# A change to a kernel

A Trainium2 kernel in raw Bass. Each change is traced through the code before it is run; then its result is given, and at the end why.

## The inputs

From the reference program:

~~~python
D_MODEL = 1024
BATCH = 1
SEQ = 128
DEPTH = 1
DEC_BATCH = 1
DEC_SEQ = 128
PAST_LEN = 128
GRID_W = 64
EPS = 1e-6
SSM_WIDTH = D_MODEL // 2
SSM_GROUP = 16
SSM_GROUPS = SSM_WIDTH // SSM_GROUP
SSM_STATE = 64
MLA_HEADS = 8
QK_NOPE = 64
QK_ROPE = 32
V_DIM = 64
Q_RANK = 384
KV_RANK = 256
MLA_WIDTH = MLA_HEADS * V_DIM
MIX_WIDTH = SSM_WIDTH + MLA_WIDTH
IN_WIDTH = SSM_WIDTH + Q_RANK + KV_RANK + QK_ROPE
IN_SPLITS = (SSM_WIDTH, SSM_WIDTH + Q_RANK, SSM_WIDTH + Q_RANK + KV_RANK)
ROPE_BASE = 10000.0
Q_BLOCK = 128
N_KEYS = 128
N_EXPERTS = N_KEYS * N_KEYS
PEER_HEADS = 8
PEER_TOPK = 16
KEY_DIM = 128
TOKEN_BLOCK = 128
kernel_name = "hymba_s5_mla_peer_prefix_dit"
F32 = jnp.float32
~~~

The reference program's inputs, by name, type and shape:

~~~text
x_prompt: float32 [1, 128, 1024]
x_sample: float32 [1, 128, 1024]
c: float32 [1, 1024]
cache_ckv: float32 [1, 1, 128, 256]
cache_krope: float32 [1, 1, 128, 32]
state_ssm: float32 [1, 1, 2, 2, 32, 64]
c_ctx: float32 [1024]
w_mod: float32 [1, 1024, 6144]
b_mod: float32 [1, 6144]
norm1: float32 [1, 1024]
w_in: float32 [1, 1024, 1184]
ssm_lam_re: float32 [1, 2, 32, 64]
ssm_lam_im: float32 [1, 2, 32, 64]
ssm_log_dt: float32 [1, 2, 32]
ssm_b_re: float32 [1, 2, 32, 64, 16]
ssm_b_im: float32 [1, 2, 32, 64, 16]
ssm_c_re: float32 [1, 2, 32, 16, 64]
ssm_c_im: float32 [1, 2, 32, 16, 64]
ssm_d: float32 [1, 512]
w_glu: float32 [1, 512, 512]
q_norm: float32 [1, 384]
w_uq: float32 [1, 384, 768]
kv_norm: float32 [1, 256]
w_uk: float32 [1, 256, 512]
w_uv: float32 [1, 256, 512]
w_out: float32 [1, 1024, 1024]
norm2: float32 [1, 1024]
w_query: float32 [1, 1024, 2048]
sub_keys: float32 [1, 8, 2, 128, 128]
u_table: float32 [1, 16384, 1024]
v_table: float32 [1, 16384, 1024]
final_norm: float32 [1024]
~~~

## The kernel

This version passes the check below. Parts that the changes do not touch are left out, as marked.

~~~python
import math
from contextlib import ExitStack
import numpy as np
import concourse.bass as bass
from concourse import mybir
F32 = mybir.dt.float32
U32 = mybir.dt.uint32
ALU = mybir.AluOpType
ACT = mybir.ActivationFunctionType
AX = mybir.AxisListType
P = 128
G = 2
D = 1024
KD = D // P
EPS = 1e-6
# ... lines 16 to 18 left out
DT = 2 * TILES
# ... lines 20 to 25 left out
QKV = QR + ROPE + KVR
# ... lines 27 to 29 left out
PH, TOPK, NKEYS = 8, 16, 128
HI = PH * 2
PICKS = PH * TOPK
BATCH = 4
NB = PICKS // BATCH
# ... lines 35 to 44 left out
LOW = -3.0e38
TWO_PI = 6.283185
LATE, LATE2, SPARE = 16, 17, 18
RING = 4096
PAGES = [(f"mod0.{k}", (0, 1, 2, 3, 4, 5, 0, 1)[k]) for k in range(8)]
PAGES += [("in_u.0", 2), ("in_u.1", 3), ("qkv.0", 4), ("qkv.1", 5), ("qkv.2", 0), ("mod1.0", 1), ("uq", 6), ("ukv", 7)]
PAGES += [(f"mod1.{k}", 1 + k % 3) for k in range(1, 8)] + [("glu", 3), ("out0.1", 1)]
PAGES += [("mod2a.0", 15), ("out1.1", 14), ("out0.0", 2), ("mod2a.1", 8), ("out1.0", 13), ("mod2a.2", 9), ("mod2a.3", 15), ("query0.0", 8), ("query0.1", 9)]
PAGES += [(f"mod2b.{i}", (15, 3)[i % 2]) for i in range(4)]
PAGES += [("query1.0", LATE2), ("query1.1", LATE), ("query2.0", 1), ("query2.1", 14), ("query3.0", 8), ("query3.1", 9)]
ORDER = {name: n for n, (name, _) in enumerate(PAGES)}
SCORED = [0, 0, 1, 2, 4, 5, 3, 6, 7]
BY_TANH = [28, 29, 30, 31]
CUBE, ROOT = 0.044715, math.sqrt(2.0 / math.pi)
FIRST_SEARCH = [15, 16, 17, 18, 20, 21, 22, 24, 25, 27]
SEARCH = {2: (54, 1), 3: (77, 2)} | {u: (32 * u - 30, 2) for u in range(4, 8)}
def row_plan():
    free = [SPARE, 15, 3, 4, 5, 2, 13]
    arriving = {11: 0, 45: 15, 54: 6, 55: 7, 86: 1, 87: 14, 92: 8}
    rows, before, uses, queue = [], [], [], [(p, None) for p in free]
    count = {}
    for pick in range(PICKS * G):
        if pick in arriving:
            queue.insert(0, (arriving[pick], None))
# ... lines 69 to 75 left out
        if pick not in ADDED and (page_ != 15 or pick >= 45):
# ... lines 77 to 83 left out
def bank_plan():
    order = [("mq0", 5), ("xT_0_0", 6), ("xT_0_1", 7), ("xT_1_0", 0), ("xT_1_1", 1), ("mcol", 4), ("W_0_0", 2), ("W_0_1", 3),
             ("W_1_0", 5), ("W_1_1", 4), ("u_0", 6), ("u_1", 7), ("u_2", 2), ("u_3", 3),
             ("W_2_0", 4), ("W_2_1", 5), ("cq_0", 6), ("kv_0", 7), ("W_3_0", 2), ("W_3_1", 3), ("mq1", 3), ("K", 4)]
    five = [1, 2, 6, 7, 0]
# ... lines 89 to 97 stand in the diff
             "row_g1_1_0", "row_g1_1_1", "qry_0_2", "h2T_1_0", "sc_0_2", "h2T_1_1", "back_1_0", "back_1_1",
             "qry_1_0", "sc_1_0", "qry_1_1", "sc_1_1", "qry_0_3", "sc_0_3", "qry_1_2", "sc_1_2", "qry_1_3", "sc_1_3",
             "row_g2_0_0", "row_g2_0_1", "row_g2_1_0", "row_g2_1_1"]
    order += [(n, four[i % 4]) for i, n in enumerate(names)]
    order += [(f"acc_{g}_{h}", 2 * g + h) for g in range(G) for h in range(2)]
    plan, uses = {}, [0] * 8
    for name, bank in order:
# ... lines 105 to 110 left out
def layer(nc, x_prompt, x_sample, consts_in, powers_in, w_mod01, w_mod2, b_mod, w_in_u, w_in_qkv, bmat, cmat,
# ... lines 112 to 115 left out
    ROW, ROW_BEFORE, ROW_USE = row_plan()
    with ExitStack() as ctx:
        def sb(name, shape, dt=F32):
            return ctx.enter_context(nc.sbuf_tensor(name, shape, dt))
        def sem(name):
            return ctx.enter_context(nc.semaphore(name))
# ... lines 122 to 128 left out
        mem = sb("mem", [P, MEM])
        late = sb("late", [P, 6176])
        yb = sb("yb", [P, 2048])
        spare_page = sb("spare_page", [P, PAGE])
        x = sb("x", [P, G, D])
        h = sb("h", [P, G, D])
        hT = sb("hT", [P, KD, G * P])
        mixT = hT
        modrow = sb("modrow", [P, 3, 512])
        brow = sb("brow", [P, 512])
        scol = sb("scol", [P, KD, 32])
        krope = sb("krope", [P, 3, ROPE])
        cqT1 = sb("cqT1", [P, QR])
        ones0 = sb("ones0", [P, 2 * SL])
# ... lines 143 to 149 stand in the diff
            cut[name] = consts[:, at:at + n]
            at += n
        ccol = cut["ccol"].rearrange("p (k g) -> p k g", k=KD)
# ... lines 153 to 159 left out
        def part(n):
            o[0] += n
            return small[:, o[0] - n:o[0]]
        msx, rstd = part(2), part(2)
        ms_a, rstd_a = part(4), part(4)
        ms_2, rstd_2 = part(2), part(2)
        ms_f, rstd_f = part(2), part(2)
        rad4 = part(DT)
        hlast = part(2 * DT)
        pair_sel = part(4)
        acol, bcol = part(G * KD).rearrange("p (g k) -> p g k", g=G), part(G * KD).rearrange("p (g k) -> p g k", g=G)
        mx, nb, rs, rr = part(8), part(8), part(8), part(8)
        dots, gel, wts = part(SLOTS), part(SLOTS), part(SLOTS)
        krt = part(2 * ROPE).rearrange("p (i a d) -> p i a d", i=2, a=1)
        ssum, rsum = part(2), part(2)
# ... lines 175 to 180 stand in the diff
            o[0] += n
            return mem[:, o[0] - n:o[0]]
        tops = part(64).rearrange("p (i n) -> p i n", i=4)
        topi = part(64).bitcast(U32).rearrange("p (i n) -> p i n", i=4)
        topf = part(64).rearrange("p (i n) -> p i n", i=4)
        best = part(UP).rearrange("p (a n) -> p a n", a=2)
        pos = part(UP).bitcast(U32).rearrange("p (a n) -> p a n", a=2)
        halves = part(2 * UP).bitcast(U32).rearrange("p (a r n) -> p a r n", a=2, r=2)
        halvesf, numbers = (part(2 * UP).rearrange("p (a r n) -> p a r n", a=2, r=2) for _ in range(2))
        def page(n):
            if n == SPARE:
                return spare_page[:, :]
            if n >= LATE:
                return late[:, PAGE * (n - LATE):PAGE * (n - LATE) + PAGE]
# ... lines 195 to 219 left out
        qryT = yb[:, 0:512].rearrange("p (i n) -> p i n", i=4)
# ... lines 221 to 229 left out
        class Attention:
            def __init__(self, g):
# ... lines 232 to 236 left out
                turned = far if g else late
# ... lines 238 to 254 left out
        tmpB = [late[:, 1024:2048], yb[:, 512:1536]]
# ... lines 256 to 258 left out
        keys_sb = page(10).rearrange("p (i n) -> p i n", i=HI)
# ... lines 260 to 269 left out
        filled = [sem(f"bank{b}_filled") for b in range(8)]
        emptied = [sem(f"bank{b}_emptied") for b in range(8)]
        landed = {p: sem(f"page{p}_landed") for p in (0, 1, 2, 3, 4, 5, 6, 7, 8, 9, 13, 14, 15, LATE, LATE2)}
        uq_tail_in = sem("uq_tail_in")
        mod_used = sem("mod_used")
        consts_here, powers_in_, x_in, b_in, c_in, brow_in, late_in = (
            sem(n) for n in ("consts_here", "powers_here", "x_in", "b_in", "c_in", "brow_in", "late_in"))
        kvb_in, keys_in, fn_in, cache_in = (sem(n) for n in ("kvb_in", "keys_in", "fn_in", "cache_in"))
        act_step, dve_step, pool_step, pool_set = sem("act_step"), sem("dve_step"), sem("pool_step"), sem("pool_set")
        silu_ready, dt_ready, lrp_ready, mag_ready, arg_ready, sine_ready, coef_used = (
            sem(n) for n in ("silu_ready", "dt_ready", "lrp_ready", "mag_ready", "arg_ready", "sine_ready", "coef_used"))
        angle_ready, tab_ready, xpow_ready, x0_ready, lag0_ready, ypow_ready = (
            sem(n) for n in ("angle_ready", "tab_ready", "xpow_ready", "x0_ready", "lag0_ready", "ypow_ready"))
        sqx_ready, rstdx_ready, xn_ready = sem("sqx_ready"), sem("rstdx_ready"), sem("xn_ready")
        cols_ready = sem("cols_ready")
        sqa_ready, rstda_ready, latent_ready, ckv_ready, krope_ready = (
            sem(n) for n in ("sqa_ready", "rstda_ready", "latent_ready", "ckv_ready", "krope_ready"))
        rad4_ready, dec_ready, bu_ready, bu_used, prod_ready, v_ready, g_ready, qd_ready, qp_ready, last_ready = (
            sem(n) for n in ("rad4_ready", "dec_ready", "bu_ready", "bu_used", "prod_ready", "v_ready", "g_ready",
                             "qd_ready", "qp_ready", "last_ready"))
        sum_ready, out_used, cols2_ready, rootd_ready = (sem(n) for n in ("sum_ready", "out_used", "cols2_ready", "rootd_ready"))
        qkv_used, first_ready = sem("qkv_used"), sem("first_ready")
        ut_in, toep_in = ([sem(f"{n}_in{c}") for c in range(NC)] for n in ("ut", "toep"))
        y_ready, ysb_ready, ysh_ready, y_read, yg_ready, ygh_ready, ssm_ready = (
            sem(n) for n in ("y_ready", "ysb_ready", "ysh_ready", "y_read", "yg_ready", "ygh_ready", "ssm_ready"))
        q_ready, k_ready, nb_ready, exp_ready, rr_ready, probs_ready = (
            sem(n) for n in ("q_ready", "k_ready", "nb_ready", "exp_ready", "rr_ready", "probs_ready"))
        g1_ready, sq2_ready, rstd2_ready, h2_ready, g2_ready = (
            sem(n) for n in ("g1_ready", "sq2_ready", "rstd2_ready", "h2_ready", "g2_ready"))
        scores_ready, best_ready, gexp_ready, idx_ready, gates_ready = (
            sem(n) for n in ("scores_ready", "best_ready", "gexp_ready", "idx_ready", "gates_ready"))
        row_landed = {p: sem(f"row{p}_landed") for p in sorted(set(ROW))}
        dots_ready, gel_ready, wts_ready, diag_ready, row_free, row_added = (
# ... lines 303 to 308 stand in the diff
        def wait_filled(eng, name):
            b, n = plan[name]
            eng.wait_ge(filled[b], n)
# ... lines 312 to 316 left out
        def page_at(name):
            return PAGES[ORDER[name]][1]
# ... lines 319 to 326 left out
        MOD = [f"mod0.{k}" for k in range(8)] + [f"mod1.{k}" for k in range(8)] + [f"mod2{s}.{i}" for s in "ab" for i in range(4)]
        SRC = {f"mod{q}.{k}": w_mod01[q, k] for q in range(2) for k in range(KD)}
        SRC |= {f"mod2{s}.{i}": w_mod2["ab".index(s), i] for s in "ab" for i in range(4)}
# ... lines 330 to 338 left out
        def _(sp):
            def wait_used(name):
                if name in MOD:
                    sp.wait_ge(mod_used, MOD.index(name) + 1)
                else:
                    wait_filled(sp, LAST_USE[name])
            def load(name):
                n, at_ = ORDER[name], page_at(name)
                prior = [p for p, where in PAGES[:n] if where == at_]
                if prior:
                    wait_used(prior[-1])
                src = SRC[name]
                sp.dma_start(page(at_)[:, 0:src.shape[1]], src).then_inc(landed[at_], 16)
# ... lines 352 to 385 left out
            load("uq")
            sp.dma_start(page(0)[:, 1344:1728], w_uq[:, 1920:2304]).then_inc(uq_tail_in, 16)
            load("ukv")
            inputs_to_chunks(3)
            for n in range(ORDER["mod1.1"], ORDER["mod1.4"]):
                load(PAGES[n][0])
            for c in range(NC):
                kernel_windows(c)
                load(f"mod1.{4 + c}")
            load("glu")
            load("out0.1")
            sp.wait_ge(last_ready, 2 * NC)
            load("mod2a.0")
            sp.wait_ge(y_ready, 2)
            load("out1.1")
            load("out0.0")
            sp.wait_ge(y_ready, NC)
            for n in range(ORDER["mod2a.1"], ORDER["mod2b.0"]):
                load(PAGES[n][0])
            sp.dma_start(page(10), keys).then_inc(keys_in, 16)
            wait_filled(sp, "at0")
            sp.dma_start(att[1].ckvn[:, 0, :], cache_ckv).then_inc(cache_in, 16)
            load("mod2b.0")
            load("mod2b.1")
            load("query1.0")
            load("mod2b.2")
            sp.wait_ge(sq2_ready, 1)
            load("query1.1")
            load("mod2b.3")
            for n in range(ORDER["query2.0"], len(PAGES)):
                load(PAGES[n][0])
            sp.wait_ge(best_ready, 8)
            sp.dma_start(fnb, final_norm.to_broadcast([P, D])).then_inc(fn_in, 16)
            for g, y in enumerate((y_prompt, y_sample)):
# ... lines 420 to 425 left out
        def _(pe):
# ... lines 427 to 433 left out
            def arrived(name):
                at_ = page_at(name)
                pe.wait_ge(landed[at_], 16 * sum(where == at_ for _, where in PAGES[:ORDER[name] + 1]))
# ... lines 437 to 441 left out
            def quad_step(q, k):
# ... lines 443 to 449 left out
                if k < KD - 1:
                    mm.then_inc(mod_used, 1)
                else:
                    finish(mm, name)
                    wait_filled(pe, name)
                    pe.sem_inc(mod_used, 1)
# ... lines 456 to 461 left out
            def pair_step(s, i):
                name, j0 = f"mq2{s}", 2 * "ab".index(s)
                out = start(name) if i == 0 else bank(name)
                arrived(f"mod2{s}.{i}")
                w = weight(f"mod2{s}.{i}", 512, 4)
                if i == 3 and s == "b":
                    pair_bias(out, j0)
                for k in range(2):
                    for j in range(2):
                        at_ = 64 * k + 32 * j
                        mm = pe.matmul(out[at_:at_ + 32, :], scol[:, 2 * i + k, :], w[:, 2 * k + j, :],
                                       start=i == 0, stop=i == 3, tile_position=(0, at_))
                if i < 3:
                    mm.then_inc(mod_used, 1)
                else:
                    finish(mm, name)
                    wait_filled(pe, name)
                    pe.sem_inc(mod_used, 1)
                if i == 0 and s == "a":
                    pair_bias(out, j0)
# ... lines 482 to 575 left out
            def latents(g, ks):
                if ks[0] == 0:
                    start(f"cq_{g}")
                    start(f"kv_{g}")
                out, out2_ = bank(f"cq_{g}"), bank(f"kv_{g}")
                for k in ks:
                    arrived(f"qkv.{k // 3}")
                    w = page(page_at(f"qkv.{k // 3}"))[:, QKV * (k % 3):QKV * (k % 3) + QKV]
                    mm = pe.matmul(out[:, 0:QR + ROPE], hT[:, k, P * g:P * g + P], w[:, 0:QR + ROPE], start=k == 0, stop=k == KD - 1)
                    if k == KD - 1:
                        finish(mm, f"cq_{g}")
                    mm = pe.matmul(out2_[:, 0:KVR], hT[:, k, P * g:P * g + P], w[:, QR + ROPE:QKV], start=k == 0, stop=k == KD - 1)
                    if k == KD - 1:
                        finish(mm, f"kv_{g}")
                    elif g and k % 3 == 2:
                        mm.then_inc(qkv_used, 1)
# ... lines 592 to 659 left out
            def gate_projection(g, ks):
                arrived("glu")
                w, out = weight("glu", SSM, 4), bank(f"glu{g}") if ks[0] else start(f"glu{g}")
                for k in ks:
                    for c in range(NC):
                        mm = pe.matmul(out[:, P * c:P * c + P], w[:, k, P * c:P * c + P], yT[:, k, g, :],
                                       start=k == 0 and c == 0, stop=k == 3 and c == NC - 1)
                if ks[-1] == 3:
                    finish(mm, f"glu{g}")
            def out_projection(g, half, ks, first=False, last=False):
                name = f"mix_{g}_{half}"
                out = start(name) if first else bank(name)
                for i, k in enumerate(ks):
                    arrived(f"out{half}.{k // 4}")
                    mixed = ygh[:, 1, k, :] if g and k < 4 else mixT[:, k, P * g:P * g + P]
                    mm = pe.matmul(out, mixed, weight(f"out{half}.{k // 4}", 512, 4)[:, k % 4, :],
                                   start=first and i == 0, stop=last and i == len(ks) - 1)
                if last:
                    finish(mm, name)
                elif g and ks[-1] == 3:
                    mm.then_inc(out_used, 1)
            def columns_turned():
                wait_emptied(pe, "mq1")
                transposes("mcs", [modrow[:, 1, P * q:P * q + P] for q in range(4)])
                wait_emptied(pe, "mq2a")
# ... lines 685 to 692 left out
            def turned_back(g, q):
                wait_emptied(pe, f"h2T_{g}_{q}")
                transposes(f"back_{g}_{q}", [hT[:, k, P * g:P * g + P] for k in range(4 * q, 4 * q + 4)])
# ... lines 696 to 710 left out
            def first_queries():
                name = "qry_0_0a"
                out = start(name)
                for q in range(2):
                    wait_emptied(pe, f"h2T_0_{q}")
                    arrived(f"query0.{q}")
                    w = weight(f"query0.{q}", 512, 4)
                    for i in range(2):
                        for k in range(4):
                            mm = pe.matmul(out[:, P * i:P * i + P], w[:, k, P * i:P * i + P], hT[:, 4 * q + k, 0:P],
                                           start=q == 0 and i == 0 and k == 0, stop=q == 1 and i == 1 and k == 3)
                finish(mm, name)
            def second_queries():
# ... lines 724 to 741 stand in the diff
                    for half in range(2):
                        start(f"acc_{g}_{half}")
                pe.wait_ge(diag_ready, summed_rank(pick))
                for half in range(2):
                    mm = pe.matmul(bank(f"acc_{g}_{half}"), diag[:, pick % DEEP, :],
                                   row_of(pick)[:, D + 512 * half:D + 512 * half + 512], start=first, stop=last)
                    if last:
                        finish(mm, f"acc_{g}_{half}")
                if not last:
                    mm.then_inc(row_free, 1)
                elif g == 0:
                    wait_filled(pe, "acc_0_1")
                    pe.sem_inc(row_free, 1)
# ... lines 755 to 814 left out
            pair_step("a", 0)
# ... lines 816 to 821 left out
            gate_projection(0, (0, 1))
            attended(0)
            gate_projection(0, (2, 3))
            pair_step("a", 1)
            wait_emptied(pe, "at0")
            out_projection(0, 0, range(4, 8), first=True)
            out_projection(0, 1, range(4, 8), first=True)
            pair_step("a", 2)
# ... lines 830 to 853 stand in the diff
            for pick in range(PICKS * G):
                if pick == 3:
                    latents_turned(1)
# ... lines 857 to 916 left out
                elif pick in (104, 105, 106, 107):
                    if pick == 104:
                        wait_emptied(pe, "mq2b")
# ... lines 920 to 923 left out
        def _(act):
            n = [0]
            def step(ins):
                n[0] += 1
                ins.then_inc(act_step, 1)
                act.wait_ge(act_step, n[0])
            def evacuate(dst, src, name):
                wait_filled(act, name)
                empties(act.copy(dst, src), name)
            def decays(u):
                act.wait_ge(g_ready, 2 * (u - 1))
                for a in range(8):
                    act.activation(dec[:, u % 2, a, :], ones0[:, :], ACT.Copy, scale=rad4[:, 8 * u + a:8 * u + a + 1]).then_inc(dec_ready, 1)
# ... lines 937 to 954 left out
            def latent_squares(g):
                for i, (name, width) in enumerate(((f"cq_{g}", QR), (f"kv_{g}", KVR))):
                    wait_filled(act, name)
                    act.activation(att[g].cqn[:, 0:width] if i == 0 else att[g].ckvn[:, g, :], bank(name)[:, 0:width], ACT.Square,
                                   accum_out=ms_a[:, 2 * g + i:2 * g + i + 1]).then_inc(sqa_ready, 1)
                act.copy(krope[:, 2 * g, :], bank(f"cq_{g}")[:, QR:QR + ROPE]).then_inc(krope_ready, 1)
            def latents_scaled(g):
# ... lines 962 to 966 left out
                empties(act.activation(a.ckvn[:, g, :], bank(f"kv_{g}")[:, 0:KVR], ACT.Copy,
                                       scale=rstd_a[:, 2 * g + 1:2 * g + 2]), f"kv_{g}")
                wait_emptied(act, f"cq_{g}")
                wait_emptied(act, f"kv_{g}")
                act.sem_inc(latent_ready, 1)
# ... lines 972 to 1009 left out
            def attention_exp(g, heads=(0, HEADS)):
# ... lines 1011 to 1019 left out
                if heads[1] == HEADS:
                    for q in range(a.banks):
                        wait_emptied(act, f"s_{g}_{q}")
                    act.sem_inc(exp_ready, 1)
# ... lines 1024 to 1027 left out
            def gate_evac(g):
                if g:
                    act.wait_ge(ssm_ready, 1)
                wait_filled(act, f"glu{g}")
                empties(act.activation(th, bank(f"glu{g}").rearrange("p (c t) -> p c t", c=NC), ACT.Tanh, scale=0.5), f"glu{g}")
# ... lines 1033 to 1035 left out
            def spread_evac(v, g, half, dst, signal):
                evacuate(dst[:, 512 * half:512 * half + 512], bank(f"row_{v}_{g}_{half}"), f"row_{v}_{g}_{half}")
                wait_emptied(act, f"row_{v}_{g}_{half}")
                act.sem_inc(signal, 1)
            def root_spread(g):
                act.wait_ge(rstd2_ready, g + 1)
                act.activation(root_diag[g], ident, ACT.Copy, scale=rstd_2[:, g:g + 1]).then_inc(rootd_ready, 1)
            def normed_evac(g, q):
                wait_filled(act, f"h2T_{g}_{q}")
                act.wait_ge(cols2_ready, 1)
                for i in range(4):
                    k = 4 * q + i
                    ins = act.activation(hT[:, k, P * g:P * g + P], bank(f"h2T_{g}_{q}")[:, P * i:P * i + P], ACT.Identity,
                                         bias=bcol[:, g, k:k + 1], scale=acol[:, g, k:k + 1])
                    if i == 3:
                        empties(ins, f"h2T_{g}_{q}")
            def back_evac(g):
                for q in range(2):
                    evacuate(h[:, g, 512 * q:512 * q + 512], bank(f"back_{g}_{q}"), f"back_{g}_{q}")
                for q in range(2):
                    wait_emptied(act, f"back_{g}_{q}")
                act.sem_inc(h2_ready, 1)
            def query(g, n):
                evacuate(qryT, bank(f"qry_{g}_{n}").rearrange("p (i n) -> p i n", i=4), f"qry_{g}_{n}")
            def scored(g, n):
                evacuate(s_sb[4 * g + n], bank(f"sc_{g}_{n}"), f"sc_{g}_{n}")
                wait_emptied(act, f"sc_{g}_{n}")
# ... lines 1063 to 1069 stand in the diff
                wait_emptied(act, name)
                act.sem_inc(scores_ready, 1)
            def soft_exp(found, lo, n_):
# ... lines 1073 to 1075 left out
            def weigh(pick):
                slot, scalar = pick % DEEP, pick % SLOTS
                cut_ = slice(scalar, scalar + 1)
                act.wait_ge(dots_ready, pick + 1)
                if pick in BY_TANH:
                    s_ = dots[:, cut_]
                    step(act.activation(inner, s_, ACT.Square, scale=math.sqrt(CUBE)))
                    step(act.activation(inner, inner, ACT.Identity, scale=s_, bias=s_))
                    step(act.activation(inner, inner, ACT.Tanh, scale=ROOT))
                    step(act.activation(half_dot, s_, ACT.Copy, scale=0.5))
                    act.activation(gel[:, cut_], inner, ACT.Identity, scale=half_dot, bias=half_dot).then_inc(gel_ready, 1)
                else:
                    act.activation(gel[:, cut_], dots[:, cut_], ACT.Gelu_apprx_tanh).then_inc(gel_ready, 1)
                act.wait_ge(gates_ready, pick // BATCH + 1)
# ... lines 1090 to 1092 left out
                act.activation(wts[:, cut_], gel[:, cut_], ACT.Copy, scale=gate[:, pick:pick + 1]).then_inc(wts_ready, 1)
# ... lines 1094 to 1098 left out
                act.activation(diag[:, slot, :], ident, ACT.Copy, scale=wts[:, cut_]).then_inc(diag_ready, 1)
# ... lines 1100 to 1108 left out
            act.activation(cang, cang, ACT.Sin, scale=-TWO_PI, bias=half_pi[:, :]).then_inc(sine_ready, 1)
            act.wait_ge(x_in, 32)
            for g in range(G):
                act.activation(h[:, g, :], x[:, g, :], ACT.Square, accum_out=msx[:, g:g + 1]).then_inc(sqx_ready, 1)
            act.wait_ge(rstdx_ready, 1)
            for g in range(G):
                act.activation(h[:, g, :], x[:, g, :], ACT.Copy, scale=rstd[:, g:g + 1]).then_inc(xn_ready, 1)
# ... lines 1116 to 1121 left out
            for r in range(2):
                act.activation(ypow[:, r, :, 0:6:5, :], cm[:, r, :, :].unsqueeze(2).to_broadcast([P, DT, 2, SP_]), ACT.Copy,
                               scale=1.0 - 2.0 * r).then_inc(lag0_ready, 1)
            act.wait_ge(angle_ready, 1)
            act.activation(tabs[:, 1, :, :], tabs[:, 1, :, :], ACT.Sin, scale=TWO_PI).then_inc(tab_ready, 1)
            input_evac(0)
            act.activation(tabs[:, 0, :, :], tabs[:, 0, :, :], ACT.Sin, scale=-TWO_PI, bias=half_pi[:, :]).then_inc(tab_ready, 1)
# ... lines 1129 to 1143 left out
            act.sem_inc(q_ready, 1)
# ... lines 1145 to 1158 left out
            evacuate(modrow[:, 1, :], bank("mq1"), "mq1")
# ... lines 1160 to 1165 left out
            act.wait_ge(yg_ready, 1)
            act.activation(ygh.rearrange("p g c t -> p c g t"), yT, ACT.Copy, scale=0.5).then_inc(ygh_ready, 1)
            attended_evac(0)
            gate_evac(0)
# ... lines 1170 to 1183 stand in the diff
            act.dma_start(new_ssm, hlT).then_inc(ssm_stored, 16)
            act.wait_ge(ckv_stored, 2 * 16)
            back_evac(0)
            evacuate(brow[:, :], bank("mq2b"), "mq2b")
            soft_exp(1, 0, TOPK)
            for pick in range(PICKS * G):
# ... lines 1190 to 1217 left out
                elif pick in BY_TANH:
                    two = 2 * BY_TANH.index(pick)
# ... lines 1220 to 1262 left out
        def _(pool):
            n = [0]
            def step(ins):
                n[0] += 1
                ins.then_inc(pool_step, 1)
                pool.wait_ge(pool_step, n[0])
# ... lines 1269 to 1279 left out
            def inverse_root(out, src, width, sem_, count, signal):
                pool.wait_ge(sem_, count)
                for lo, hi, w in width:
                    step(pool.tensor_scalar(src[:, lo:hi], src[:, lo:hi], 1.0 / w, EPS, ALU.mult, ALU.add))
                pool.tensor_tensor(out, src, half_neg[:, 0:src.shape[1]], ALU.pow).then_inc(signal, 1)
# ... lines 1285 to 1302 left out
            def s5_sums(u):
# ... lines 1304 to 1311 left out
                for r, op in ((0, ALU.add), (1, ALU.subtract)):
# ... lines 1313 to 1315 left out
            def s5_turns(u):
# ... lines 1317 to 1319 left out
                for r in range(2):
                    pool.wait_ge(qp_ready, 2 * u + 2)
                    pool.tensor_tensor(view(u, r), view(u, r), view(u, 2 + r), ALU.add).then_inc(sum_ready, 1)
            def s5_last(u):
                pool.wait_ge(sum_ready, 2 * u + 2)
                hl = hlast.rearrange("p (d r c j) -> p d r c j", d=2, r=2, c=NC)
                for r in range(2):
                    pool.tensor_copy(hl[:, :, r, u, :], view(u, r)[:, :, 0, CHUNKS].rearrange("p (d j) -> p d j", d=2)).then_inc(last_ready, 1)
            def available(page_, pick):
                if page_ == SPARE:
                    return
                if page_ == 15:
                    if pick < 45:
                        pool.wait_ge(mod_used, MOD.index("mod2b.2") + 1)
                    else:
                        wait_filled(pool, "at1")
                elif page_ == 3:
                    pool.wait_ge(mod_used, MOD.index("mod2b.3") + 1)
                elif page_ in (4, 5):
                    pool.wait_ge(qkv_used, page_ - 3)
                elif page_ in (2, 13):
                    pool.wait_ge(out_used, 1 + (2, 13).index(page_))
                elif page_ == 0:
                    wait_filled(pool, "q_1_1")
                elif page_ in (6, 7):
                    pool.wait_ge(sq2_ready, 2)
                elif page_ in (1, 14):
                    wait_filled(pool, "qry_1_2")
                else:
                    wait_filled(pool, "qry_1_3")
# ... lines 1350 to 1356 stand in the diff
                elif ROW_BEFORE[pick] in ADDED:
# ... lines 1358 to 1365 stand in the diff
                    s5_sums(u + 1)
                if u == 1:
                    inverse_root(rstd_a[:, 0:2], ms_a[:, 0:2], [(0, 1, QR), (1, 2, KVR)], sqa_ready, 2, rstda_ready)
                if u == 2:
                    pool.wait_ge(latent_ready, 1)
                    pool.wait_ge(kvb_in, 16)
# ... lines 1372 to 1378 stand in the diff
                    inverse_root(rstd_a[:, 2:4], ms_a[:, 2:4], [(0, 1, QR), (1, 2, KVR)], sqa_ready, 4, rstda_ready)
                if pick == 53:
                    inverse_root(rstd_2[:, 1:2], ms_2[:, 1:2], [(0, 1, D)], sq2_ready, 2, rstd2_ready)
                if pick == 4 * (NB + 8):
                    inverse_root(rstd_f[:, 0:1], ms_f[:, 0:1], [(0, 1, D)], sqf_ready, 1, rstdf_ready)
            inverse_root(rstd_f[:, 1:2], ms_f[:, 1:2], [(0, 1, D)], sqf_ready, 2, rstdf_ready)
        @block.vector
        def _(dve):
            n = [0]
            def step(ins):
                n[0] += 1
                ins.then_inc(dve_step, 1)
                dve.wait_ge(dve_step, n[0])
            def tt(out, a, b, op):
                step(dve.tensor_tensor(out, a, b, op))
# ... lines 1394 to 1397 left out
            tt(lr, lre, dtv, ALU.mult)
# ... lines 1399 to 1468 left out
            dve.sem_inc(cols_ready, 1)
# ... lines 1470 to 1482 left out
            dve.tensor_tensor(ya, ya, spare, ALU.subtract).then_inc(ypow_ready, 1)
# ... lines 1484 to 1486 left out
            dve.scalar_tensor_tensor(yb_, yb_, -1.0, spare, ALU.mult, ALU.subtract).then_inc(ypow_ready, 1)
            dve.wait_ge(ypow_ready, 2)
            dve.sem_inc(coef_used, 1)
            def s5_products(u):
# ... lines 1491 to 1497 left out
                dve.sem_inc(bu_used, 1)
            def s5_scans(u):
# ... lines 1500 to 1503 left out
                for r in range(2):
                    dve.wait_ge(v_ready, 2 * u + r + 1)
                    dve.tensor_tensor_scan(work[u][:, 2 * r + 1, :], dec[:, u % 2, :, :].rearrange("p a n -> p (a n)"),
                                           work[u][:, 2 * r, :], 0.0, ALU.mult, ALU.add).then_inc(g_ready, 1)
# ... lines 1508 to 1522 left out
            def gated(g):
                dve.wait_ge(ygh_ready, 1)
                wait_emptied(dve, f"glu{g}")
                dve.scalar_tensor_tensor(ygh[:, 1, :, :] if g else mixT[:, 0:4, 0:P], th, 1.0, ygh[:, g, :, :],
                                         ALU.add, ALU.mult).then_inc(ssm_ready, 1)
# ... lines 1528 to 1541 left out
            def residual(g, half):
                name, cut_ = f"mix_{g}_{half}", slice(512 * half, 512 * half + 512)
                dve.wait_ge(g1_ready, 2 * g + 2)
                wait_filled(dve, name)
                empties(dve.tensor_tensor(tmpB[g][:, cut_], bank(name), g1b[g][:, cut_], ALU.mult), name)
                wait_emptied(dve, name)
                tt(x[:, g, cut_], x[:, g, cut_], tmpB[g][:, cut_], ALU.add)
            def norm_columns():
                wait_filled(dve, "mcs")
                wait_filled(dve, "mcc")
                sh = bank("mcs").rearrange("p (q j c) -> p c q j", q=4, j=4)
                sc = bank("mcc").rearrange("p (q j c) -> p c q j", q=4, j=4)
                for half in range(2):
                    ks = slice(4 * half, 4 * half + 4)
                    step(dve.tensor_copy(bcol[:, :, ks], sc[:, 0:G, :, 2 + half]))
                    step(dve.scalar_tensor_tensor(acol[:, :, ks], sc[:, 0:G, :, half], 1.0, bcol[:, :, ks], ALU.add, ALU.add))
                    tt(acol[:, :, ks], acol[:, :, ks], n2col[:, ks].unsqueeze(1).to_broadcast([P, G, 4]), ALU.mult)
                    step(dve.tensor_copy(bcol[:, :, ks], sh[:, 0:G, :, 2 + half]))
                dve.sem_inc(cols2_ready, 1)
                dve.sem_inc(emptied[plan["mcs"][0]], 1)
                dve.sem_inc(emptied[plan["mcc"][0]], 1)
            def normed_first():
                wait_filled(dve, "h2T_0_0")
                for k in range(4):
                    ins = dve.tensor_scalar(hT[:, k, 0:P], bank("h2T_0_0")[:, P * k:P * k + P], acol[:, 0, k:k + 1], bcol[:, 0, k:k + 1],
                                            ALU.mult, ALU.add)
                    if k == 3:
                        empties(ins, "h2T_0_0")
            def square_sum(g):
# ... lines 1571 to 1576 stand in the diff
                step(dve.tensor_tensor(tmp[:, 0], src, cs, ALU.mult))
                for r in range(2):
                    for s_ in range(2):
                        at_, of = 16 * r + 8 * s_, 16 * r + 8 * (1 - s_)
                        step(dve.tensor_tensor(tmp[:, 1, :, at_:at_ + 8], src[:, :, of:of + 8], sn[:, :, at_:at_ + 8], ALU.mult))
                tail(dve.tensor_tensor(dst, tmp[:, 0], tmp[:, 1], ALU.add))
# ... lines 1583 to 1588 left out
            def tables_first(u, heads):
                dve.wait_ge(scores_ready, heads[1] if u == 0 else SCORED.index(u) + 1)
                tables = slice(2 * heads[0], 2 * heads[1])
                keys_ = [s_sb[u][:, NKEYS * r:NKEYS * r + NKEYS] for r in range(2 * heads[0], 2 * heads[1])]
                top8(keys_, s2, tops[:, tables], topi[:, tables], 0)
            def tables_second(heads):
                lo, hi = heads
                n_, tables = hi - lo, slice(2 * lo, 2 * hi)
                top8([s2[:, r, :] for r in range(2 * n_)], s2, tops[:, tables], topi[:, tables], 8)
# ... lines 1598 to 1624 left out
            def top8(rows, spare, out_v, out_i, first_):
                for r, row in enumerate(rows):
                    last = dve.max(out_v[:, r, first_:first_ + 8], row)
                step(last)
                for r, row in enumerate(rows):
                    last = dve.max_index(out_i[:, r, first_:first_ + 8], out_v[:, r, first_:first_ + 8], row)
                    if first_ == 0:
                        last = dve.match_replace(spare[:, r, :], out_v[:, r, 0:8], row, LOW)
# ... lines 1633 to 1635 left out
            def number(u, heads=(0, 2), ranks=(0, TOPK)):
# ... lines 1637 to 1653 left out
                dve.sem_inc(idx_ready, (hi - lo) * m // BATCH)
            def normalise(u, part_, heads=(0, 2)):
# ... lines 1656 to 1661 left out
                dve.sem_inc(gates_ready, n_ * BATCH)
            def product(pick):
# ... lines 1664 to 1666 left out
                dve.wait_ge(row_landed[ROW[pick]], 16 * ROW_USE[pick])
                dve.tensor_tensor_reduce(out=row[:, 0:D], in0=row[:, 0:D], in1=h[:, pick // PICKS, :],
                                         scale=1.0, scalar=0.0, op0=ALU.mult, op1=ALU.add,
                                         accum_out=dots[:, slot:slot + 1]).then_inc(dots_ready, 1)
# ... lines 1671 to 1681 left out
            def add_experts(g):
# ... lines 1683 to 1695 left out
                dve.tensor_tensor_reduce(out=out2, in0=x[:, g, :], in1=x[:, g, :], scale=1.0, scalar=0.0,
                                         op0=ALU.mult, op1=ALU.add, accum_out=ms_f[:, g:g + 1]).then_inc(sqf_ready, 1)
# ... lines 1698 to 1718 left out
            softmax_max(0, 1)
            skip(2)
            softmax_sum(0)
# ... lines 1722 to 1741 stand in the diff
                    add_row(pick - 2)
                if pick in (1, 2):
                    search(0, 4 + pick)
# ... lines 1745 to 1753 left out
                elif pick in FIRST_SEARCH:
                    search(1, FIRST_SEARCH.index(pick))
# ... lines 1756 to 1760 left out
                elif pick == 44:
                    residual(1, 0)
# ... lines 1763 to 1780 left out
    half = ROPE // 2
# ... lines 1782 to 1787 left out
def by_unit(a):
# ... lines 1789 to 1792 left out
    order = (n + 3, n + 4) + tuple(range(n)) + (n + 1, n, n + 2)
# ... lines 1794 to 1806 left out
    return np.eye(P, dtype=np.float32).reshape(P, 2, STEP, SP_).transpose(0, 2, 1, 3).reshape(P, P)
def modulation_steps(w):
    w = np.asarray(w).reshape(KD, P, 12, 512)
    first = w[:, :, 0:8].reshape(KD, P, 2, 2048).transpose(2, 0, 1, 3)
    last = w[:, :, 8:12].reshape(4, 2, P, 2, 2, 512).transpose(3, 0, 2, 1, 4, 5).reshape(2, 4, P, 2048)
# ... lines 1812 to 1816 left out
def kernel(**inputs):
# ... lines 1818 to 1834 left out
    arrays = {
# ... lines 1836 to 1839 left out
        "w_in_qkv": by_partition(np.concatenate([w_in[:, SSM:SSM + QR], w_in[:, SSM + QR + KVR:], w_in[:, SSM + QR:SSM + QR + KVR]],
                                                axis=1), QKV)[0],
# ... lines 1842 to 1861 left out
~~~

## The check

Each version is built for the chip and then run in the instruction-level simulator with its race detector on. The run must end, and the outputs must be finite and agree with the reference within bounds. A version can fail by a data race, a semaphore race, a deadlock, NaN or inf, wrong values, a read of memory that it has not written, or a refusal by the build. The simulator fills memory that was never written with NaN and refuses most reads of bytes that still belong to an earlier tile.

## Change 1, to the kernel above

~~~diff
--- before.py
+++ after.py
@@ -89,9 +89,9 @@
     names = ["cqT_0", "ckvT_0", "q_0_0", "q_0_1", "k0", "v0", "qT_0_0", "qT_0_1", "kT_0_0", "kT_0_1", "s_0_0", "s_0_1"]
     order += [(n, five[i % 5]) for i, n in enumerate(names)]
     order += [("pT_0_0", 7), ("pT_0_1", 1), ("row_g1_0_0", 0), ("row_g1_0_1", 6), ("glu0", 4), ("at0", 2)]
-    order += [("mix_0_0", 0), ("mix_0_1", 7), ("mq2a", 3), ("mcs", 1), ("mcc", 2), ("glu1", 6), ("cq_1", 4), ("kv_1", 5),
-              ("h2T_0_0", 1), ("h2T_0_1", 2), ("mq2b", 3), ("qry_0_0a", 6), ("sc_0_0a", 7), ("qry_0_0b", 1), ("sc_0_0b", 2),
-              ("hlast", 7), ("back_0_0", 6), ("back_0_1", 7), ("mix_1_0", 2), ("mix_1_1", 6)]
+    order += [("mix_0_0", 0), ("mix_0_1", 7), ("mq2a", 3), ("mcs", 1), ("mcc", 2), ("glu1", 0), ("cq_1", 4), ("kv_1", 5),
+              ("h2T_0_0", 1), ("h2T_0_1", 2), ("mq2b", 3), ("qry_0_0a", 6), ("sc_0_0a", 6), ("qry_0_0b", 1), ("sc_0_0b", 2),
+              ("hlast", 6), ("back_0_0", 7), ("back_0_1", 7), ("mix_1_0", 2), ("mix_1_1", 6)]
     four = [7, 4, 5, 3]
     names = ["cqT_1", "ckvT_1", "q_1_0", "q_1_1", "qry_0_1", "k1", "sc_0_1", "k2", "v1", "v2", "kT_1_0", "kT_1_1", "kT_2_0", "kT_2_1",
              "qT_1_0", "qT_1_1", "s_1_0", "s_1_1", "s_1_2", "s_1_3", "pT_1_0", "pT_1_1", "pT_1_2", "pT_1_3", "at1",
@@ -143,7 +143,7 @@
         half_neg = sb("half_neg", [P, 4])
         half_pi = sb("half_pi", [P, 1])
         consts = sb("consts", [P, sum(n for _, n in CONSTS)])
-        small = sb("small", [P, 819])
+        small = sb("small", [P, 826])
         psum = ctx.enter_context(nc.psum_tensor("psum", [P, 8, 512], F32))
         cut, at = {}, 0
         for name, n in CONSTS:
@@ -175,6 +175,8 @@
         idx = part(PICKS * G).bitcast(U32)
         gate = part(PICKS * G)
         first_idx = part(1).bitcast(U32)
+        second_idx = part(1).bitcast(U32)
+        second_sums, second_numbers, second_gap, second_lead = part(2), part(2), part(1), part(1)
         inner, half_dot = part(1), part(1)
         o = [12 * PAGE + DEEP * P]
         def part(n):
@@ -303,6 +305,10 @@
             sem(n) for n in ("dots_ready", "gel_ready", "wts_ready", "diag_ready", "row_free", "row_added"))
         sqf_ready, rstdf_ready, y_out_ready, stored = sem("sqf_ready"), sem("rstdf_ready"), sem("y_out_ready"), sem("stored")
         ckv_stored, ssm_stored = sem("ckv_stored"), sem("ssm_stored")
+        low_added, low_squared, second_ready = sem("low_added"), sem("low_squared"), sem("second_ready")
+        ms_low = msx[:, 0:1]
+        first_qT = yb[:, 1536:2048].rearrange("p (i n) -> p i n", i=4)
+        low_squares = late[:, 2048:2560]
         block = ctx.enter_context(nc.Block())
         def bank(name):
             return psum[:, plan[name][0], :]
@@ -724,18 +730,18 @@
                 start("qry_0_0b")
                 query_part("qry_0_0b", 0, 0, 2)
                 finish(query_part("qry_0_0b", 0, 0, 3), "qry_0_0b")
-            def score_parts(name, n, parts):
+            def score_parts(name, n, parts, turned=qryT):
                 pe.wait_ge(keys_in, 16)
                 out = start(name)
                 for i in parts:
-                    mm = pe.matmul(out[:, P * i:P * i + P], qryT[:, i, :], keys_sb[:, 4 * n + i, :], start=True, stop=True)
+                    mm = pe.matmul(out[:, P * i:P * i + P], turned[:, i, :], keys_sb[:, 4 * n + i, :], start=True, stop=True)
                 finish(mm, name)
             def scores(g, n):
                 wait_emptied(pe, f"qry_{g}_{n}")
                 score_parts(f"sc_{g}_{n}", n, range(4))
             def first_scores(half):
                 wait_emptied(pe, f"qry_0_0{'ab'[half]}")
-                score_parts(f"sc_0_0{'ab'[half]}", 0, range(2 * half, 2 * half + 2))
+                score_parts(f"sc_0_0{'ab'[half]}", 0, range(2 * half, 2 * half + 2), first_qT)
             def accumulate(pick):
                 g, first, last = pick // PICKS, pick % PICKS == 0, pick % PICKS == PICKS - 1
                 if first:
@@ -830,24 +836,25 @@
             pair_step("a", 3)
             pe.wait_ge(ssm_ready, 1)
             out_projection(0, 0, range(4), last=True)
+            out_projection(0, 1, range(4), last=True)
             columns_turned()
-            out_projection(0, 1, range(4), last=True)
-            gate_projection(1, (0, 1, 2, 3))
+            gate_projection(1, (0, 1))
             pair_step("b", 0)
             normed_turned(0, 0)
             normed_turned(0, 1)
             pe.wait_ge(y_read, NC)
             latents(1, (0,))
             first_queries()
+            turned_back(0, 0)
+            first_scores(0)
             pair_step("b", 1)
-            first_scores(0)
+            pair_step("b", 2)
             second_queries()
-            pair_step("b", 2)
             first_scores(1)
+            pair_step("b", 3)
+            gate_projection(1, (2, 3))
             finish(pe.transpose(start("hlast")[0:2 * DT, 0:P], hlast, ident), "hlast")
-            turned_back(0, 0)
             turned_back(0, 1)
-            pair_step("b", 3)
             latents(1, (1, 2, 3, 4, 5, 6, 7))
             for half in range(2):
                 out_projection(1, half, range(4), first=True)
@@ -1063,7 +1070,7 @@
                 act.sem_inc(scores_ready, 1)
             def first_query(half):
                 name, two = f"qry_0_0{'ab'[half]}", slice(2 * half, 2 * half + 2)
-                evacuate(qryT[:, two, :], bank(name).rearrange("p (i n) -> p i n", i=4)[:, two, :], name)
+                evacuate(first_qT[:, two, :], bank(name).rearrange("p (i n) -> p i n", i=4)[:, two, :], name)
             def first_scored(half):
                 name, two = f"sc_0_0{'ab'[half]}", slice(256 * half, 256 * half + 256)
                 evacuate(s_sb[0][:, two], bank(name)[:, two], name)
@@ -1170,14 +1177,15 @@
             act.dma_start(new_ckv, ckv_out).then_inc(ckv_stored, 16)
             act.dma_start(new_krope, krope[:, 0, :]).then_inc(ckv_stored, 16)
             evacuate(modrow[:, 2, :], bank("mq2a"), "mq2a")
-            gate_evac(1)
+            act.wait_ge(low_added, 1)
+            act.activation(low_squares, x[:, 0, 0:512], ACT.Square, accum_out=ms_low).then_inc(low_squared, 1)
             root_spread(0)
             normed_evac(0, 1)
-            act.wait_ge(ssm_ready, 2)
             first_query(0)
             first_scored(0)
             first_query(1)
             first_scored(1)
+            gate_evac(1)
             wait_filled(act, "hlast")
             step(act.copy(hlT, bank("hlast")[0:2 * DT, 0:P]))
             act.sem_inc(emptied[plan["hlast"][0]], 1)
@@ -1350,7 +1358,9 @@
             def gather(pick):
                 if pick == 0:
                     pool.wait_ge(first_ready, 1)
-                elif pick == 1 or pick % BATCH == 0:
+                elif pick == 1:
+                    pool.wait_ge(second_ready, 1)
+                elif pick == 2 or pick % BATCH == 0:
                     pool.wait_ge(idx_ready, pick // BATCH + 1)
                 if ROW_BEFORE[pick] is None:
                     available(ROW[pick], pick)
@@ -1358,8 +1368,9 @@
                     pool.wait_ge(row_added, added_rank(ROW_BEFORE[pick]))
                 else:
                     pool.wait_ge(row_free, summed_rank(ROW_BEFORE[pick]))
+                number_ = (first_idx, second_idx)[pick] if pick < 2 else idx[:, pick:pick + 1]
                 pool.indirect_dma_start(row_of(pick), None, uv_table,
-                                        bass.IndirectOffsetOnAxis(ap=idx[:, pick:pick + 1] if pick else first_idx, axis=0)).then_inc(row_landed[ROW[pick]], 16)
+                                        bass.IndirectOffsetOnAxis(ap=number_, axis=0)).then_inc(row_landed[ROW[pick]], 16)
             s5_sums(0)
             for u in range(NC):
                 if u + 1 < NC:
@@ -1372,7 +1383,11 @@
                     pool.tensor_tensor(ckv_out, att[0].ckvn[:, 0, :], kvb, ALU.mult).then_inc(ckv_ready, 1)
                 s5_turns(u)
                 s5_last(u)
-            inverse_root(rstd_2[:, 0:1], ms_2[:, 0:1], [(0, 1, D)], sq2_ready, 1, rstd2_ready)
+            pool.wait_ge(low_squared, 1)
+            step(pool.tensor_scalar(ms_low, ms_low, 1.0 / D, EPS, ALU.mult, ALU.add))
+            pool.wait_ge(sq2_ready, 1)
+            step(pool.tensor_scalar(ms_2[:, 0:1], ms_2[:, 0:1], 1.0 / D, ms_low, ALU.mult, ALU.add))
+            pool.tensor_tensor(rstd_2[:, 0:1], ms_2[:, 0:1], half_neg[:, 0:1], ALU.pow).then_inc(rstd2_ready, 1)
             for pick in range(PICKS * G):
                 gather(pick)
                 if pick == 4:
@@ -1571,6 +1586,18 @@
                 dve.tensor_tensor_reduce(out=tmpB[g], in0=x[:, g, :], in1=x[:, g, :], scale=1.0, scalar=0.0,
                                          op0=ALU.mult, op1=ALU.add, accum_out=ms_2[:, g:g + 1]).then_inc(sq2_ready, 1)
                 dve.wait_ge(sq2_ready, g + 1)
+            def prompt_squares():
+                high = x[:, 0, 512:D]
+                dve.tensor_tensor_reduce(out=tmpB[0][:, 512:D], in0=high, in1=high, scale=1.0, scalar=0.0,
+                                         op0=ALU.mult, op1=ALU.add, accum_out=ms_2[:, 0:1]).then_inc(sq2_ready, 1)
+                dve.wait_ge(sq2_ready, 1)
+            def second_number():
+                other = slice(1, None, -1)
+                tt(second_sums, tops[:, 0, 0:2], tops[:, 1, other], ALU.add)
+                step(dve.scalar_tensor_tensor(second_numbers, topi[:, 0, 0:2], float(NKEYS), topi[:, 1, other], ALU.mult, ALU.add))
+                tt(second_lead, second_sums[:, 0:1], second_sums[:, 1:2], ALU.is_ge)
+                tt(second_gap, second_numbers[:, 0:1], second_numbers[:, 1:2], ALU.subtract)
+                dve.scalar_tensor_tensor(second_idx, second_gap, second_lead, second_numbers[:, 1:2], ALU.mult, ALU.add).then_inc(second_ready, 1)
             def rotary(dst, src, tmp, heads, tail):
                 cs = rope[:, 0:1, :].to_broadcast([P, heads, ROPE])
                 sn = rope[:, 1:2, :].to_broadcast([P, heads, ROPE])
@@ -1722,20 +1749,22 @@
             probs_scaled(0)
             skip(3)
             gated(0)
+            residual(0, 0)
+            dve.sem_inc(low_added, 1)
+            residual(0, 1)
+            prompt_squares()
             norm_columns()
-            residual(0, 0)
-            residual(0, 1)
-            square_sum(0)
-            gated(1)
             normed_first()
             tables_first(0, (0, 1))
             dve.scalar_tensor_tensor(first_idx, topi[:, 0, 0:1], float(NKEYS), topi[:, 1, 0:1], ALU.mult, ALU.add).then_inc(first_ready, 1)
+            second_number()
             tables_second((0, 1))
             pairs_first((0, 1))
             number(0, (0, 1), (0, 8))
             pairs_second(0, (0, 1))
             number(0, (0, 1), (8, TOPK))
             normalise(0, 0, (0, 1))
+            gated(1)
             for pick in range(PICKS * G):
                 product(pick)
                 if pick - 2 in ADDED:
~~~

### Trace

1. The diff, hunk by hunk.
   - `bank_plan`: `glu1` moves 6→0, `sc_0_0a` 7→6, `hlast` 7→6, `back_0_0` 6→7.
   - `small` grows from 819 to 826 columns.
   - New parts: `second_idx`, `second_sums`, `second_numbers`, `second_gap`, `second_lead`.
   - New semaphores `low_added`, `low_squared`, `second_ready`. New views: `ms_low` on msx, `first_qT` on yb[1536:2048], `low_squares` on late[2048:2560].
   - `score_parts` takes `turned`; `first_scores` passes `first_qT`.
   - PE order: `mix_0_1` finishes before `columns_turned`; `gate_projection(1, ...)` is split into (0,1) and (2,3), with the second part after `pair_step("b", 3)`; `turned_back(0, 0)` moves earlier; the pair steps are reordered.
   - ACT: `first_query` writes `first_qT`; a square of x's low half is added; `gate_evac(1)` moves after `first_scored(1)`; the wait `ssm_ready` ≥ 2 goes.
   - Pool: pick 1 gathers by `second_idx`; the root for group 0 takes two partial sums.
   - DVE: `prompt_squares` and `second_number` are added, `norm_columns` moves after the residuals, `gated(1)` moves after `normalise`.

2. Small size: `second_idx` 1 + sums 2 + numbers 2 + gap 1 + lead 1 = 7, and 819 + 7 = 826. The growth is 28 bytes per partition. It closes.

3. Do the plan order and the PE order agree on each changed bank?
   - Bank 0: `mix_0_0`, then `glu1`. The next user is `acc_0_0`, at pick 0.
   - Bank 6: `row_g1_0_1`, `qry_0_0a`, `sc_0_0a`, `hlast`, `mix_1_1`. PE issues `first_queries`, `first_scores(0)`, `hlast`, then group 1's out projection: the same order.
   - Bank 7: `mix_0_1`, `back_0_0`, `back_0_1`, then `cqT_1`. PE agrees.
   - Does `back_0_1` in the same bank as `back_0_0` block? `back_evac(0)` evacuates q=0 before it waits for the q=1 fill, so PE can start the second. It closes.

4. Is the accumulation of `glu1` safe across the split? `start=k == 0 and c == 0` clears bank 0 once. The other columns find clear bits and overwrite. The Trainium skill's PSUM page says `first_mm` clears the bank's bits over the written quadrants. No other matmul group uses bank 0 between the halves. The bits survive, so the split is sound in PSUM.

5. The split also prolongs the read of the weights. `weight("glu", SSM, 4)` reads the page of `glu`, which is page 3 by `("glu", 3)`. Which load reuses page 3 next? The list `(f"mod2b.{i}", (15, 3)[i % 2])` puts `mod2b.1` and `mod2b.3` on page 3. For `load("mod2b.1")`, `prior = [p for p, where in PAGES[:n] if where == at_]`. The entries on page 3 are `mod0.3`, `in_u.1`, `mod1.2`, `mod1.5`, `glu`, so `prior[-1]` is `glu`.

6. `wait_used("glu")`: `glu` is not in `MOD`, so SP executes `wait_filled(sp, LAST_USE["glu"])`. The table `LAST_USE` is in a part left out, and the diff does not change it. Before the change the last matmuls that read page 3 as `glu` are those of `gate_projection(1, (0, 1, 2, 3))`, which end in `finish(mm, "glu1")`. A fill that protects the page must therefore be `glu1` or a later one. An earlier fill, such as `glu0`, would have let the DMA overwrite page 3 while group 1's projection was still to read it.

7. PE's new order by hand:
   - `gate_projection(1, (0, 1))` issues k=0,1. `ks[-1]` is 1, so there is no `finish` and `filled[0]` does not rise for `glu1`.
   - `pair_step("b", 0)` needs `mod2b.0` on page 15, whose prior is `mod2a.3`. `pair_step("a", 3)` released that through `mod_used`.
   - `normed_turned`, `latents(1, (0,))`, `first_queries`, `turned_back(0, 0)` and `first_scores(0)` follow.
   - `pair_step("b", 1)` calls `arrived("mod2b.1")`. The count on page 3 is six: the five above and `mod2b.1`, so PE waits for `landed[3]` ≥ 96.
   - Only after `b` 1, `b` 2 and `b` 3 does `gate_projection(1, (2, 3))` reach `finish(mm, "glu1")`.

8. SP by hand: after the cache load come `load("mod2b.0")` and `load("mod2b.1")`. The latter waits for the `glu1` fill. `landed[3]` stands at 5 × 16 = 80. The sixth increment comes only from the DMA that SP has not issued. PE waits for 96 before it issues the matmul that would fill `glu1`. The circle is SP waits on `filled[0]`, PE waits on `landed[3]`.

9. Can another increment meet either wait? In bank 0 the fill after `mix_0_0` is `glu1`; the next, `acc_0_0`, is started in PE's pick loop, beyond the blocked instruction. No other printed load on page 3 follows before `mod2b.1`. Each engine runs its own stream in order, so neither wait can be skipped. If the unseen entry named a fill later than `glu1`, that fill would either also lie behind `b` 1, or be one now issued before the second half, in which case the DMA would overwrite weights not yet read. No printed line offers a safe reading.

10. Did the old order close the circle? There the full `gate_projection(1, ...)` stood before `pair_step("b", 0)`, so `glu1` was filled before PE wanted `mod2b.1`. The change removed exactly that order.

11. The remaining places, briefly. `low_squares` covers the first 512 columns of page `LATE2`, and `query1.0` lands there. In SP's list that load follows `mod2b.1`; nothing printed makes it wait for `low_squared`, so a race there is possible, but it lies behind the blocked load. `first_qT` is yb[1536:2048], clear of `qryT` (0:512) and `tmpB[1]` (512:1536). Where `yT` and `th` lie is left out, so their later reads cannot be settled.

12. `second_number`: the candidate sums are t0[0]+t1[1] and t0[1]+t1[0], and the reversed slice gives two elements. gap × lead + second number selects the first when its sum is at least as large. The largest number is below 16384, exact in fp32. Each producer is stepped before its reader. Pool waits for `second_ready` ≥ 1. It closes.

13. The root: `ms_low` = low/1024 + EPS, then `ms_2` = high/1024 + `ms_low`. Pool waits for `low_squared`, then its own `step`, then `sq2_ready`. ACT's wait for `low_added` depends on `mix_0_0` and `g1_ready`, both issued before the blocked PE instruction. No second circle there.

14. Weighing: the circle of steps 5 to 9 arises on every schedule, given that `LAST_USE["glu"]` names group 1's projection. The possible overwrite of `LATE2` comes after the load that never issues. The run is forecast to stop with SP at the load of `mod2b.1` and PE at `pair_step("b", 1)`.

Verdict before the run: it deadlocks (chance of passing: 3 in 100).

### Result

The version deadlocked.

~~~text
DeadlockException: Deadlock detected!
simulate(): machine quiescent with 42 timeline(s) still parked — deadlock:
  core 0 I-1254: parked on SemWait { wait: SyncWait { sync_type: semaphore, id: 119, ant_name: Some("page3_landed"), wait_mode: sem_ge_imm, wait_value: Some(96), wait_reg: None }, receive_overhead_ns: 29 }
  core 0 I-169: parked on SemWait { wait: SyncWait { sync_type: semaphore, id: 100, ant_name: Some("bank0_filled"), wait_mode: sem_ge_imm, wait_value: Some(6), wait_reg: None }, receive_overhead_ns: 0 }
  core 0 I-3001: parked on SemWait { wait: SyncWait { sync_type: semaphore, id: 101, ant_name: Some("bank1_filled"), wait_mode: sem_ge_imm, wait_value: Some(8), wait_reg: None }, receive_overhead_ns: 8 }
[cut]
~~~

## Trying a fix

Steps 5 to 9 found it: page3_landed at 96 is PE in pair_step("b", 1); bank0_filled at 6 is the glu1 fill, likely SP's wait. Separately, dropping ACT's ssm_ready wait at 2 left PE's group 1 out_projection unordered after gated(1).

~~~diff
--- before.py
+++ after.py
@@ -845,4 +845,5 @@
             pe.wait_ge(y_read, NC)
             latents(1, (0,))
+            gate_projection(1, (2, 3))
             first_queries()
             turned_back(0, 0)
@@ -853,8 +854,8 @@
             first_scores(1)
             pair_step("b", 3)
-            gate_projection(1, (2, 3))
             finish(pe.transpose(start("hlast")[0:2 * DT, 0:P], hlast, ident), "hlast")
             turned_back(0, 1)
             latents(1, (1, 2, 3, 4, 5, 6, 7))
+            pe.wait_ge(ssm_ready, 2)
             for half in range(2):
                 out_projection(1, half, range(4), first=True)
~~~

The glu1 fill now precedes pair_step("b", 1), so mod2b.1 can load. It still follows normed_turned, likely ordered after low_squared, and precedes the first_qT write. The ssm_ready wait restores the order before ygh is read; gated(1) needs only PE work already issued, so no circle is expected. The unprinted places of yT and th, and later accesses hidden by the deadlock, remain the risk. Chance of passing: 77 in 100.

The patched version passed the check.

The pass confirms that the patch cures the circle; the patched version was not run on a chip. No run tested the wait for `ssm_ready` at 2 alone, so its need rests on the printed lines. The forecast guessed at left-out lines, those of `normed_turned` and those of the DVE steps ahead of `gated(1)`, and the pass does not locate `yT` or `th`. The patch gives up `gate_projection(1, (2, 3))` behind the `b` steps, and the rest of the change stays.

## Why change 1 failed

The rule comes from the code: a stream may not wait for a load whose issue waits on that stream's later instruction. Before the change the whole of `gate_projection(1, (0, 1, 2, 3))` stood ahead of every `b` step. A chip would hang too, since its engines also run in-order streams joined only by semaphores.

The trace in hindsight. The forecast of a deadlock was right, and by the real cause. Steps 5 to 9 decided it. Step 6 rested on the left-out `LAST_USE`; `glu1` is the sixth name on bank 0 in the printed plan, so the wait on `bank0_filled` at 6 fits it.

Step 11 is false: "nothing printed makes it wait for `low_squared`". Pool waits for `low_squared` before `rstd2_ready`; ACT's `root_spread(0)` waits for that and precedes `first_query(0)`; PE's `first_scores(0)` needs `qry_0_0a` emptied, and in the failing version `glu1` fills only later. SP waits for that fill before `query1.0`, so the suspected race was ordered. The layout doubt over `yT` and `th` is not settled by this result.

Step 1 noted that ACT's wait for `ssm_ready` ≥ 2 goes, but no step asked what else it ordered. It stood before `first_query(0)`, whose evacuation PE needs, and so kept group 1's `out_projection` behind `gated(1)`. The patched version waits on PE itself.

To carry over. When a matmul group is split or moved later on PE, find which page load waits for its fill, and check that no instruction now ahead of that fill on PE waits for the same load, or for anything that the loading stream issues only after it. When a wait is dropped, also find what it ordered through other engines.
